# A change to a kernel

A Trainium2 kernel in raw Bass. Each change is traced through the code before it is run; then its result is given, and at the end why.

## The inputs

From the reference program:

~~~python
D_MODEL = 1024
BATCH = 1
SEQ = 256
DEPTH = 2
N_EVEN = (DEPTH + 1) // 2
N_ODD = DEPTH // 2
MLSTM_HEADS = 4
MLSTM_HEAD_DIM = 128
MLSTM_W = MLSTM_HEADS * MLSTM_HEAD_DIM
MLSTM_CHUNK = 128
CONV_K = 4
NSA_HEADS = 8
NSA_GROUPS = 2
NSA_HPG = NSA_HEADS // NSA_GROUPS
NSA_HEAD_DIM = 64
NSA_W = NSA_HEADS * NSA_HEAD_DIM
NSA_KV_W = NSA_GROUPS * NSA_HEAD_DIM
CMP_LEN = 32
CMP_STRIDE = 16
CMP_HIDDEN = 128
SEL_BLOCK = 64
SEL_TOPK = 16
WINDOW = 512
Q_BLOCK = 128
ROPE_THETA = 500000.0
ROPE_DIM = NSA_HEAD_DIM // 4
EVEN_MIX_W = MLSTM_W + NSA_W
MLSTM_SPLITS = (MLSTM_W,) * 5 + (MLSTM_HEADS, MLSTM_HEADS)
NSA_SPLITS = (NSA_W,) + (NSA_KV_W,) * 6 + (3 * NSA_HEADS, NSA_W)
MLSTM_COLS = sum(MLSTM_SPLITS)
NSA_COLS = sum(NSA_SPLITS)
EVEN_IN_COLS = MLSTM_COLS + NSA_COLS
HGRN_HEADS = 8
HGRN_HEAD_DIM = 128
HGRN_W = HGRN_HEADS * HGRN_HEAD_DIM
HGRN_CHUNK = 64
ODD_IN_COLS = 4 * HGRN_W
EPS = 1e-6
NEG = -1e30
N_MIXERS = 3
POOL_WINDOWS = (2, 4, 8, 16)
SGU_CHUNK = 128
def setup_inputs(seed=0):
    out = dict(first_inputs(seed))
    for name, value in second_inputs(seed + 1).items():
        if name != "x":
            out[name + "_2"] = value
    return out
def setup_inputs(seed=0):
    import zlib
    import numpy as np
    out = dict(_drawn_inputs(seed))
    spreads = {}
    factors = {'norm_w': 2.876,
     'mlstm_conv_b': 22.182,
     'mlstm_head_norm': 8.0,
     'nsa_q_norm': 8.0,
     'nsa_k_norm': 8.0,
     'cmp_k_pos': 8.0,
     'cmp_v_pos': 3.764,
     'hgrn_head_norm': 20.189,
     'sgu_ln_g_2': 38.056,
     'sgu_ln_b_2': 200.0,
     'sgu_b_s_2': 26.128,
     'od_b_in': 4.008,
     'ada_b_2': 8.0,
     'norm_mix_g_2': 5.767,
     'norm_mlp_g_2': 8.0,
     'pool_w_2': 2.799,
     'pool_scale_2': 8.0}
    for name, (base, spread) in spreads.items():
        noise = np.random.default_rng([zlib.crc32(name.encode()), seed]).standard_normal(out[name].shape)
        drawn = base * np.exp(spread * noise) if base else spread * noise
        out[name] = __import__('jax').numpy.asarray(drawn.astype(out[name].dtype))
    for name, factor in factors.items():
        out[name] = (out[name] * factor).astype(out[name].dtype)
    return out
~~~

## The kernel

This version passes the check below. Parts that the changes do not touch are left out, as marked.

~~~python
from contextlib import ExitStack
import concourse.bass as bass
from concourse import mybir
F32 = mybir.dt.float32
F32R = mybir.dt.float32r
I32 = mybir.dt.int32
ALU = mybir.AluOpType
ACT = mybir.ActivationFunctionType
AX = mybir.AxisListType.X
P = 128
T = 256
NT = T // P
D = 1024
KT = D // P
CW = 256
EPS = 1e-6
LN_EPS = 1e-5
NEG = -1e30
MH = 4
MW = MH * P
NH, NG, ND = 8, 2, 64
# ... lines 22 to 24 left out
C_NQ = C_GATE + 2 * MH
C_KV = C_NQ + NW_
C_GT = C_KV + 6 * NG * ND
C_NZ = C_GT + 3 * NH
NGATE = 2 * MH + 3 * NH
CMP_LEN, CMP_STRIDE = 32, 16
NCMP = (T - CMP_LEN) // CMP_STRIDE + 1
CPAD = 32
TAPS = 4
HH = 8
LEVELS = 7
FF = 4 * D
FT = FF // P
POOLS = (2, 4, 8, 16)
# ... lines 39 to 45 stand in the diff
    _at += _w
NCST = _at
PA = dict(nw=0, b20=16, bnq=36, bkv=40, bnz=46, cvb=50, mhn=58, qn=62, kn=63, kpos=66, vpos=82)
NA_ROWS = 98
PB = dict(cvw=128, odb=160, lbl=192, hhn=208, fg=216, c=224, psc=232)
# ... lines 51 to 54 left out
HN = HK * CW
# ... lines 56 to 60 left out
def constants():
    import numpy as np
    c = np.zeros((P, NCST), np.float32)
    def put(name, a):
        lo, hi = _c[name]
        c[: a.shape[0], lo:hi] = a.reshape(a.shape[0], hi - lo)
    i = np.arange(P)
# ... lines 68 to 75 stand in the diff
    ok = (np.arange(NCMP) * CMP_STRIDE + CMP_LEN - 1)[None, None] <= t[:, :, None]
    put("mc", np.where(ok, 0.0, NEG).astype(np.float32))
    put("mc01", ok.astype(np.float32))
    half = ND // 8
    prm = np.zeros((P, P), np.float32)
    for g in range(NG):
        for d in range(half):
            prm[g * ND + d + half, g * ND + d] = -1.0
            prm[g * ND + d, g * ND + d + half] = 1.0
    put("prm", prm)
    inv = (np.float32(500000.0) ** (-np.arange(half, dtype=np.float32) / half)).astype(np.float32)
    ang = np.arange(T, dtype=np.float32)[None] * inv[:, None]
    cos, sin = np.ones((P, T), np.float32), np.zeros((P, T), np.float32)
    for g in range(NG):
# ... lines 90 to 95 left out
    sel = np.zeros((MH, MH, P), np.float32)
    for h in range(MH):
        sel[h, h] = 1.0
# ... lines 99 to 104 left out
    lv.append(np.eye(P, dtype=np.float32))
# ... lines 106 to 112 left out
def weight_chunks(A):
# ... lines 114 to 120 left out
    def paired(n, c0):
        for j in range(2):
            hs = []
            for h in range(2):
                parts = []
# ... lines 126 to 195 left out
        for h, parts in enumerate(halves):
# ... lines 197 to 205 left out
def build(nc, A, cst_dram, out_dram):
    ctx = ExitStack()
    with ctx:
        sems = {}
        def S(name):
            if name not in sems:
                sems[name] = ctx.enter_context(nc.semaphore("s_" + name))
            return sems[name]
# ... lines 214 to 229 left out
        rstd = sb("rstd", [P, T])[:, :]
        AR = 20640
        with nc.sbuf_tensor("ar", [P, AR], F32) as ar:
# ... lines 233 to 236 left out
        def K(name):
            lo, hi = _c[name]
            return cst[:, lo:hi]
        idn, one = K("idn"), K("one")
        hx = hT[:, :, PADW:PADW + T]
        sq = hT[:, :, :].rearrange("p b t -> p (b t)")[:, 0:KT * T]
        def cut(at, size, pat=None, **kw):
            v = ar[:, at:at + size]
            return v.rearrange(pat, **kw) if pat else v
        qkp = cut(0, 8 * 259, "p (b t) -> p b t", t=259)
        qkc = cut(2072, 2048, "p (b t) -> p b t", t=T)
# ... lines 248 to 255 stand in the diff
        PT1 = cut(6656, 4096, "p (h y k) -> p h y k", h=NH, y=4)
        PT0 = cut(10752, 2048, "p (h y k) -> p h y k", h=NH, y=2)
        PTc = cut(12800, 512, "p (a g k) -> p a g k", a=NT, g=NG)
        XK = cut(9240, 512, "p (g t) -> p g t", g=NG)
        XV = cut(9752, 512, "p (g t) -> p g t", g=NG)
        kcvc = cut(10264, 512, "p (y t) -> p y t", y=2)
        CR = cut(10776, 960, "p (y m g n) -> p y m g n", y=2, m=16, g=NG)
# ... lines 263 to 268 stand in the diff
        nz = cut(at, 1024); at += 1024
        R = cut(at, 1536 + NCMP); at += 1552
        R2 = cut(at, 1536 + NCMP); at += 1552
        vsw = cut(at, 512, "p (y a n) -> p y a n", y=2, a=NT); at += 512
# ... lines 273 to 275 left out
        hb = cut(0, 2048)
        hk = cut(2048, 2048)
        hq = cut(4096, 2048)
        hz = cut(6144, 2048)
        ht = cut(8192, 2048, "p (a n) -> p a n", a=NT)
        L3 = [cut(10240, 2048), cut(12288, 2048), cut(14336, 2048)]
        ATm = cut(16384, 2048, "p (n j) -> p n j", n=2 * HH)
# ... lines 283 to 289 stand in the diff
        lng = bcb[:, 804:804 + D]
        lnb = cut(16384, 1024)
        bsb = cut(17408, 1024, "p (h t) -> p h t", h=8)
        wsT = cut(18432, 1024, "p (h t) -> p h t", h=8)
        wst = K("lvl").rearrange("p (h t) -> p h t", h=8)
# ... lines 295 to 304 left out
        def small(n):
            smat[0] += n
            assert smat[0] <= 1024
            return sm[:, smat[0] - n:smat[0]]
        gt = small(NT * NGATE).rearrange("p (a n) -> p a n", a=NT)
        acol = small(NT * MH).rearrange("p (a n) -> p a n", a=NT)
        cs = small(KT)
        mx1, mx0, mxc = small(16), small(16), small(16)
        sm1, sm0, smc = small(16), small(16), small(16)
        hk_ = small(NG * NCMP + 2)
        hv_ = small(NG * NCMP + 2)
        hvp = small(NG * 4 * CPAD)
        w2k, w2v = small(ND), small(ND)
        lb, lbt, oml, nodb = small(HH), small(HH), small(HH), small(HH)
# ... lines 319 to 324 stand in the diff
        splits = [x for x in halves if x["split"]]
        chunk_at = {name: i for i, (name, _, _) in enumerate(chunks)}
        landed = [0] * NF
        for x in halves:
            x["slot"] = x["i"] % NF
            landed[x["slot"]] += 16 * len(x["parts"])
# ... lines 331 to 396 left out
        def got(eng, name):
            ahead(eng, name)
            b, n = place[name]
            eng.wait_ge(S(f"full{b}"), n)
            return ps[b]
        def free(ins, name):
            ins.then_inc(S(f"free{place[name][0]}"), 1)
        def done(eng, name):
            ahead(eng, name)
            b, n = place[name]
            eng.wait_ge(S(f"free{b}"), n)
        ahead_of = {}
        def ahead(eng, name):
            for e, f in ahead_of.values():
                if e is eng:
                    f(name)
        block = ctx.enter_context(nc.Block())
        @block.tensor
        def _(pe):
            def begin(name, n=1):
                b = count["unit"] % NBANK
                count["unit"] += 1
                if fills[b]:
                    pe.wait_ge(S(f"free{b}"), fills[b])
                fills[b] += 1
                place[name] = (b, fills[b])
                horizon[name] = 2 * (count["chunk"] + n - 1) + NS if n else 0
                return ps[b]
            def end(ins, name):
                ins.then_inc(S(f"full{place[name][0]}"), 1)
            mm = pe.matmul
            def chunk(name, product, last, k_tiles=HK, w=CW, first=None):
                assert chunk_at[name] == count["chunk"], name
                count["chunk"] += 1
                for h in range(2):
                    x = halves[2 * chunk_at[name] + h]
                    if x["split"]:
                        pe.wait_ge(S("wl" + x["low"]), x["low_n"])
                        hi = wh[:, x["sslot"], :].rearrange("p (k n) -> p k n", n=w)
                        lo = wl[:, x["sslot"], :].rearrange("p (k n) -> p k n", n=w)
                    else:
                        pe.wait_ge(S(f"w{x['slot']}"), x["landed"])
                        hi = lo = wf[:, x["slot"], :].rearrange("p (k n) -> p k n", n=w)
# ... lines 440 to 458 left out
            def feat(name, sem=None, at=0):
                o = begin(name)
                def product(hi, lo, k):
                    if sem and k % 2 == 0:
                        pe.wait_ge(sem, at + k // 2 + 1)
                    for j in range(2):
                        c = slice(j * P, (j + 1) * P)
                        ins = three(o[:, j * T:(j + 1) * T], hi[:, c], lo[:, c], hh[:, k, :], hl[:, k, :],
                                    k == 0 and j == 0, k == KT - 1)
                    return ins
                end(chunk(name, product, name), name)
            def tok(name, c0=0, n=CW, sem=None):
                o = begin(name)
                def product(hi, lo, k):
                    if sem and k % 2 == 0:
                        pe.wait_ge(sem, k // 2 + 1)
                    for a in range(NT):
                        t = slice(a * P, (a + 1) * P)
                        ins = three(o[:, a * n:(a + 1) * n], hh[:, k, t], hl[:, k, t], hi[:, c0:c0 + n],
                                    lo[:, c0:c0 + n], k == 0 and a == 0, k == KT - 1)
                    return ins
                end(chunk(name, product, name), name)
# ... lines 481 to 490 left out
            def sumsq(n):
                o = begin(f"ss{n}")
                for k in range(KT):
                    if k % 2 == 0:
                        pe.wait_ge(S("sq"), 4 * n + k // 2 + 1)
# ... lines 496 to 513 left out
            def vectors(i, sem, n):
                pe.wait_ge(S(sem), 16 * DMAS[sem])
# ... lines 516 to 536 left out
            pe.wait_ge(S("arow"), 1)
            o = begin("aT")
            for a in range(NT):
                ins = pe.transpose(o[:, a * MH:(a + 1) * MH], arow[:, a * P:(a + 1) * P], idn[0:MH, 0:MH])
            end(ins, "aT")
            def spread_rows(nm, row, sem):
                pe.wait_ge(S("ld_cst"), 16)
                pe.wait_ge(S(sem), 1)
                for i in range(2):
                    o = begin(f"{nm}{i}")
                    for j in range(2):
                        h = 2 * i + j
                        ins = mm(o[:, j * T:(j + 1) * T], K("sel")[0:MH, h * P:(h + 1) * P], row, start=True, stop=True)
# ... lines 550 to 563 stand in the diff
                mm(o[:, 0:T], qkc[:, MH + h, 0:P], qkc[:, h, :], start=True, stop=True)
                ins = mm(o[:, T:T + P], qkc[:, MH + h, P:T], qkc[:, h, P:T], start=True, stop=True)
                end(ins, f"st{h}")
            o = begin("hid")
            pe.wait_ge(S("CR"), 8)
            for y, n in enumerate(("cmp_k_w1", "cmp_v_w1")):
                def product(w, _, m):
                    return mm(o[:, y * 32:y * 32 + 2 * NCMP], w, CR[:, y, m, :, :], start=(m == 0), stop=(m == 15))
                ins = chunk(n, product, "hid" if y else None, 2 * HK, P)
            end(ins, "hid")
# ... lines 574 to 590 stand in the diff
            for g in range(NG):
                mm(o[g * ND:(g + 1) * ND, 0:NCMP], w2k, hk_[:, g * NCMP:(g + 1) * NCMP], start=True, stop=True)
            pe.wait_ge(S("hvp"), 1)
# ... lines 594 to 600 stand in the diff
            feat("o1")
            ada(0, 2)
# ... lines 603 to 613 stand in the diff
            pe.wait_ge(S("rope"), 1)
            for i in range(4):
                o = begin(f"s0_{i}")
                for j in range(2):
                    hd = 2 * i + j
                    g, b = hd // NR, hd % NR
                    gs = slice(g * ND, (g + 1) * ND)
                    for y in range(2):
                        c = (2 * j + y) * P
                        ins = mm(o[:, c:c + P], R[gs, b * T:b * T + P], R[gs, (4 + y) * T:(4 + y) * T + P],
                                 start=True, stop=True)
                end(ins, f"s0_{i}")
            pe.wait_ge(S("ropec"), 1)
            for g in range(NG):
                o = begin(f"sc{g}")
                gs = slice(g * ND, (g + 1) * ND)
                for a in range(NT):
                    for b in range(NR):
                        c = (a * NR + b) * NCMP
                        ins = mm(o[:, c:c + NCMP], R[gs, b * T + a * P:b * T + (a + 1) * P], R[gs, 1536:1536 + NCMP],
                                 start=True, stop=True)
                end(ins, f"sc{g}")
            for hd in range(NH):
                g, b = hd // NR, hd % NR
                gs = slice(g * ND, (g + 1) * ND)
                o = begin(f"s1_{hd}")
                for y in range(2):
                    ins = mm(o[:, y * T:(y + 1) * T], R[gs, b * T + P:b * T + T], R[gs, (4 + y) * T:(5 + y) * T],
# ... lines 642 to 647 stand in the diff
            pe.wait_ge(S("P0"), 1)
            for i in range(4):
                o = begin(f"t0_{i}")
                for j in range(4):
                    ins = pe.transpose(o[:, j * P:(j + 1) * P], P0[:, 2 * i + j // 2, j % 2, :], idn)
                end(ins, f"t0_{i}")
            pe.wait_ge(S("Pc"), 1)
            o = begin("tc")
            for j in range(4):
                ins = pe.transpose(o[:, j * P:(j + 1) * P],
                                   Pc[:, j // 2, 4 * (j % 2):4 * (j % 2) + 4, :].rearrange("p h n -> p (h n)"), idn)
            end(ins, "tc")
            pe.wait_ge(S("P1"), 1)
            for hd in range(NH):
                o = begin(f"t1_{hd}")
# ... lines 663 to 669 left out
            for i in range(2):
                o = begin(f"av{i}")
                for j in range(2):
                    b = 2 * i + j
                    for g in range(NG):
                        hd = g * NR + b
                        gs = slice(g * ND, (g + 1) * ND)
                        for a in range(NT):
                            dst = o[gs, j * T + a * P:j * T + (a + 1) * P]
# ... lines 679 to 712 left out
            for l in range(LEVELS + 1):
                level(l)
                if l < 4:
                    feat(f"hz{l}")
# ... lines 717 to 722 left out
            for i in range(4):
                o = begin(f"ho{i}")
                for j in range(2):
                    h = 2 * i + j
                    v0, v1 = ht[:, 0, h * P:(h + 1) * P], ht[:, 1, h * P:(h + 1) * P]
                    mm(o[:, j * T:j * T + P], v0, ATm[:, 2 * h, :], start=True, stop=True)
# ... lines 729 to 738 stand in the diff
            for g in range(4):
                begin(f"pw{g}")
            def product(w, _, n):
                g, k = n // 2, n % 2
# ... lines 743 to 745 left out
                for j in range(2):
                    ins = mm(ps[b][:, j * T:(j + 1) * T], w[:, j * P:(j + 1) * P], pl[:, n, :],
                             start=(k == 0 and j == 0), stop=(k == 1), skip_group_check=True)
                if k == 1 and g < 3:
                    end(ins, f"pw{g}")
                return ins
            end(chunk("pool", product, "pw3", first="pw1"), "pw3")
# ... lines 753 to 786 left out
            for j in range(4, 8):
                tok(f"si{j}", sem=S("hp4") if j == 4 else None)
# ... lines 789 to 843 left out
        BV, BVS, BVW, BG, BF, BI = 0, 512, 640, 768, 800, 804
# ... lines 845 to 861 left out
        def _(sp):
# ... lines 863 to 866 left out
            for dst, src in loads["ld_A"]:
                sp.dma_start(dst, src).then_inc(S("ld_A"), 16)
            na = 0
            for kind, x in items:
                if kind == "w" and x["i"] == NF:
                    for nm in ("ld_B", "ld_C", "ld_b", "ld_m"):
                        for dst, src in loads[nm]:
                            sp.dma_start(dst, src).then_inc(S(nm), 16)
# ... lines 875 to 895 left out
        def _(g):
            ahead_of["P"] = (g, lambda name: keep("P", g, name))
            def full(name):
                ahead(g, name)
                b, n = place[name]
                g.wait_ge(S(f"full{b}"), n)
# ... lines 902 to 905 left out
            g.wait_ge(S("ET"), 1)
            g.wait_ge(S("ld_cst"), 16)
            tri = K("tri").unsqueeze(1).broadcast_to([P, MH, P])
            g.tensor_tensor(ET[:, :, 0:P], ET[:, :, 0:P], tri, ALU.mult).then_inc(S("ETm"), 1)
            g.tensor_tensor(ET[:, :, T:T + P], ET[:, :, T:T + P], tri, ALU.mult).then_inc(S("ETm"), 1)
# ... lines 911 to 932 left out
            for dst, src in loads["ld_s"]:
                g.dma_start(dst, src).then_inc(S("ld_s"), 16)
# ... lines 935 to 951 left out
        def _(act):
            ahead_of["A"] = (act, lambda name: keep("A", act, name))
            chain = [0]
            def A_(out, in_, f=ACT.Identity, **kw):
                return act.activation(out, in_, f, **kw)
# ... lines 957 to 960 left out
            def pc(c):
                return par[:, c:c + 1]
            def flat(v):
                return v.rearrange("p b t -> p (b t)")
            def roots(names, dst, n):
                for i, nm in enumerate(names):
                    free(A_(dst[:, i * n:(i + 1) * n], got(act, nm)[:, 0:n], ACT.Sqrt, bias=EPS), nm)
            def norm(n, prev, shift=None):
                A_(early, one[:, 0:1], ACT.Sqrt)
                for i in range(4):
                    if n:
                        done(act, f"{prev}{i}")
                    A_(sq[:, i * 512:(i + 1) * 512], flat(xT[:, 2 * i:2 * i + 2, :]),
                       ACT.Square).then_inc(S("sq"), 1)
# ... lines 975 to 977 left out
                for q in range(4):
# ... lines 979 to 981 left out
                    else:
                        l, c = shift
                        for k in (2 * q, 2 * q + 1):
                            ins = A_(hx[:, k, :] if n == 2 else hh[:, k, :], hx[:, k, :],
                                     bias=mod[:, l, c + k:c + k + 1])
                    ins.then_inc(S(f"hh{n}"), 1)
            def parts(src, at, sem, before):
                ahead(act, before)
                act.wait_ge(*sem)
                A_(flat(hh[:, at:at + 2, :]), src, ACT.Copy).then_inc(S("yh"), 1)
# ... lines 992 to 996 left out
            def whole(name, dst, f=ACT.Identity, n=512):
                free(A_(dst, got(act, name)[:, 0:n], f), name)
# ... lines 999 to 1006 left out
            A_(cs, par[:, PB["c"]:PB["c"] + KT], ACT.Silu).then_inc(S("cs"), 1)
# ... lines 1008 to 1017 left out
            step(A_(erow, trow, ACT.Exp, scale=-1.0))
            A_(erow, erow, ACT.Ln, bias=1.0).then_inc(S("lnf"), 1)
            for i in range(2):
                both(f"nq{i}", lambda j: R[:, (2 * i + j) * T:(2 * i + j + 1) * T], ACT.Identity,
                     lambda j: pc(PA["bnq"] + 2 * i + j))
            ahead(act, "ksvs")
            act.wait_ge(S("conv"), 1)
            A_(flat(qkc), flat(qkc), ACT.Silu).then_inc(S("qkc"), 1)
            ahead(act, "kwvw")
            act.wait_ge(S("bg"), 1)
            A_(erow, trow, ACT.Exp, scale=-1.0).then_inc(S("erow"), 1)
            done(act, "nq1")
            done(act, "ksvs")
            done(act, "kwvw")
            A_(sq[:, 0:1536], R[:, 0:1536], ACT.Square).then_inc(S("sqR"), 1)
# ... lines 1033 to 1041 stand in the diff
            def gate(nm, i):
                t, f, c = dict(o=(og, ACT.Sigmoid, PA["b20"] + 12), z=(zg, ACT.Silu, PA["b20"] + 16),
# ... lines 1044 to 1057 stand in the diff
                    gate("nz", 0)
                ahead(act, ("s0_3", "sc1", "nz0")[i])
                act.wait_ge(S("smax"), i + 1)
                v = v[:, :, :, 0:NCMP] if i == 1 else v
                A_(v, v, ACT.Exp).then_inc(S("sexp"), 1)
            gate("nz", 1)
            for i in range(4):
                whole(f"t0_{i}", PT0[:, 2 * i:2 * i + 2, :, :].rearrange("p h y k -> p (h y k)"))
            whole("tc", PTc.rearrange("p a g k -> p (a g k)"))
            for h in range(0, NH, 2):
                whole(f"t1_{h}", PT1[:, h, :, :].rearrange("p y k -> p (y k)"))
            for i in range(2):
                parts(og[:, i * 512:(i + 1) * 512], 2 * i, (S("yA"), 1), "nz1")
# ... lines 1071 to 1086 left out
            A_(hb2, hb, ACT.Ln).then_inc(S("hln"), 1)
            for i in range(4):
                both(f"qp{i}", lambda j: hq[:, (2 * i + j) * T:(2 * i + j + 1) * T], ACT.Silu,
                     lambda j: pc(PB["odb"] + 16 + 2 * i + j))
            for i in range(4):
                done(act, f"iv{i}")
            for l in range(LEVELS + 1):
                ahead(act, "dg_3" if l < 3 else f"lv{l - 3}_3")
                act.wait_ge(S("LE"), l + 1)
                A_(L3[l % 3], L3[l % 3], ACT.Exp).then_inc(S("LX"), 1)
                if 1 <= l <= 4:
                    both(f"hz{l - 1}", lambda j: hz[:, (2 * l - 2 + j) * T:(2 * l - 1 + j) * T], ACT.Silu,
                         lambda j: pc(PB["odb"] + 24 + 2 * l - 2 + j))
            for i in range(2):
                whole(f"lv7_{i}", AT2[:, 4 * i:4 * i + 4, :].rearrange("p h j -> p (h j)"))
            for i in range(4):
# ... lines 1103 to 1111 stand in the diff
                def copy(j):
                    done(act, f"w1_{l}_{j}")
                    A_(flat(h1h[:, 2 * j:2 * j + 2, :]), r2[j % 2], ACT.Copy).then_inc(S("h1h"), 1)
                for j in range(FF // CW):
                    o = got(act, f"w1_{l}_{j}")
# ... lines 1117 to 1121 left out
                copy(FF // CW - 1)
            mlp(0, "pw")
            norm(4, "w2_0_", (1, 0))
            for j in range(4):
                o = got(act, f"si{4 + j}")
# ... lines 1127 to 1129 left out
            for a in range(NT):
                act.wait_ge(S("xc"), a + 1)
                A_(sq[:, a * D:(a + 1) * D], xc[:, a, :], ACT.Square, accum_out=vr[:, a:a + 1]).then_inc(S("vr"), 1)
            act.wait_ge(S("vr"), NT)
            A_(vr, vr, ACT.Sqrt, scale=1.0 / D, bias=LN_EPS).then_inc(S("vs"), 1)
            for j in range(1, 4):
                whole(f"si{j}", flat(uT[:, 2 * j:2 * j + 2, :]), ACT.Gelu)
            for i in range(4):
                parts(flat(xc)[:, i * 512:(i + 1) * 512], 2 * i, (S("yS"), i + 1), f"mx{i}")
            mlp(1, "so")
            norm(6, "w2_1_")
            for i in (0, 2):
                whole(f"f{i}", ot[:, i // 2, (i % 2) * 512:(i % 2 + 1) * 512])
        @block.vector
        def _(dve):
            ahead_of["V"] = (dve, lambda name: keep("V", dve, name))
            chain = [0]
            def V(ins):
                chain[0] += 1
                ins.then_inc(S("v"), 1)
                dve.wait_ge(S("v"), chain[0])
            def pc(c):
# ... lines 1152 to 1163 stand in the diff
                    ins.then_inc(S(f"hs{n}"), 1)
                scale(0)
                scale(1)
                for q in range(4):
                    if n not in (2, 6):
# ... lines 1169 to 1171 left out
                        else:
                            l, c = shift
                            for k in (2 * q, 2 * q + 1):
                                ins = stt(hl[:, k, :], hx[:, k, :], mod[:, l, c + k:c + k + 1], hh[:, k, :], ADD, SUB)
# ... lines 1176 to 1179 left out
            def parts(src, at):
                yparts[0] += 1
                dve.wait_ge(S("yh"), yparts[0])
                tt(hl[:, at:at + 2, :].rearrange("p b t -> p (b t)"), src,
                   hh[:, at:at + 2, :].rearrange("p b t -> p (b t)"), SUB).then_inc(S("yp"), 1)
# ... lines 1185 to 1207 left out
            l0, l1 = par[:, PB["lbl"]:PB["lbl"] + HH], par[:, PB["lbl"] + HH:PB["lbl"] + 2 * HH]
            V(tt(lbt, l0, l1, MAX))
            tt(lb, l0, lbt, SUB)
            tt(oml, l1, lbt, SUB).then_inc(S("lbx"), 1)
            ts(nodb, par[:, PB["odb"]:PB["odb"] + HH], -1.0, None, MUL).then_inc(S("ndb"), 1)
# ... lines 1213 to 1218 left out
            tt(gt[:, :, MH:2 * MH], gt[:, :, MH:2 * MH],
               bcb[:, BF:BF + MH].unsqueeze(1).broadcast_to([P, NT, MH]), ADD).then_inc(S("gt"), 1)
# ... lines 1221 to 1225 left out
            def tokens(name, dst, c0, b0, n, last=True):
                o = got(dve, name)
                ins = tt(dst, o[:, c0:c0 + NT * n].rearrange("p (a n) -> p a n", a=NT),
                         bcb[:, b0:b0 + n].unsqueeze(1).broadcast_to([P, NT, n]), ADD)
                free(ins, name)
            free(dve.tensor_copy(ifrow, got(dve, "gtT")[0:MH, :]), "gtT")
            done(dve, "gtT")
            stt(trow, frow, -1.0, frow, MUL, MAX).then_inc(S("absf"), 1)
# ... lines 1234 to 1236 left out
            for tap in range(TAPS):
# ... lines 1238 to 1247 left out
                if tap == 1:
# ... lines 1249 to 1253 left out
                    tt(arow, irow, brow, SUB).then_inc(S("arow"), 1)
                    dve.wait_ge(S("arow"), 1)
                    dve.tensor_tensor_scan(grow, orow, arow, 0.0, MUL, MAX).then_inc(S("grow"), 1)
                    dve.wait_ge(S("grow"), 1)
                    tt(trow, brow, grow, ADD).then_inc(S("bg"), 1)
# ... lines 1259 to 1272 left out
            for y in range(2):
                ins = ts(kcvc[:, y, :], o[:, y * T:(y + 1) * T], pc(PA["bkv"] + y), None, ADD)
            free(ins, "kcvc")
            done(dve, "kcvc")
            for y, X in enumerate((XK, XV)):
                for g in range(NG):
                    src = kcvc[g * ND:(g + 1) * ND, y, :]
                    dve.tensor_copy(X[0:ND, g, :], src)
                    ins = dve.tensor_copy(X[ND:P, g, 0:T - 1], src[:, 1:T])
            V(ins)
            for y, (X, pos) in enumerate(((XK, PA["kpos"]), (XV, PA["vpos"]))):
                for g in range(NG):
                    xv = X[:, g, :].rearrange("p (n s) -> p s n", s=CMP_STRIDE)
                    for u in range(2):
                        tt(CR[:, y, 8 * u:8 * u + 8, g, :], xv[:, 0:CMP_STRIDE:2, u:u + NCMP],
# ... lines 1288 to 1299 stand in the diff
                     f"st{h}")
            done(dve, "hid")
            hv4 = hvp.rearrange("p (g i n) -> p g i n", g=NG, i=4)
            for g in range(NG):
# ... lines 1304 to 1317 stand in the diff
            free(dve.tensor_copy(VC, o[:, 64:64 + P]), "cmp2")
            done(dve, "cmp2")
            tt(sq[:, kc], R[:, kc], R[:, kc], MUL).then_inc(S("sqc"), 1)
            for i in range(4):
                ins = ts(VC4[:, i, :], VC, K("rg")[:, i:i + 1], None, MUL)
            ins.then_inc(S("VC4"), 1)
            for i in range(3):
                free(tt(R[:, i * 512:(i + 1) * 512].rearrange("p (b t) -> p b t", t=T),
                        got(dve, f"pr{i}")[:, :].rearrange("p (b t) -> p b t", t=T),
                        K("sin").unsqueeze(1).broadcast_to([P, 2, T]), MUL), f"pr{i}")
            r6 = R2[:, 0:1536].rearrange("p (b t) -> p b t", t=T)
# ... lines 1329 to 1347 stand in the diff
            pcv = Pc[:, :, :, 0:NCMP]
            g3 = gt[:, :, 8:NGATE].rearrange("p a (h c) -> p a h c", c=3)
            sets = [(v, mx.rearrange("p (a b) -> p a b", a=sh[1]), su.rearrange("p (a b) -> p a b", a=sh[1]), gv, sh)
                    for v, mx, su, gv, sh in ((P0, mx0, sm0, g3[:, 0, :, 1:3], [P, NH, 2, P]),
                                              (pcv, mxc, smc, g3[:, :, :, 0], [P, NT, NH, NCMP]),
                                              (P1, mx1, sm1, g3[:, 1, :, 1:3], [P, NH, 2, T]))]
            def less_max(i):
                v, mx, _, _, sh = sets[i]
                V(dve.tensor_reduce(mx, v, AX, MAX))
                tt(v, v, mx.unsqueeze(3).broadcast_to(sh), SUB).then_inc(S("smax"), 1)
            def weigh(i, before):
                v, _, su, gv, sh = sets[i]
                ahead(dve, before)
# ... lines 1361 to 1372 left out
            for g in range(NG):
                hs = slice(g * NR, (g + 1) * NR)
                o = got(dve, f"sc{g}")
                free(tt(pcv[:, :, hs, :], o[:, 0:NT * NR * NCMP].rearrange("p (a h n) -> p a h n", a=NT, h=NR),
                        mc[:, :, hs, :], ADD), f"sc{g}")
# ... lines 1378 to 1381 left out
            for h in range(NH):
                free(tt(P1[:, h, :, :], got(dve, f"s1_{h}")[:, :].rearrange("p (y k) -> p y k", y=2),
                        m1.unsqueeze(1).broadcast_to([P, 2, T]), ADD), f"s1_{h}")
            for h in range(NH):
                done(dve, f"s1_{h}")
            less_max(2)
# ... lines 1388 to 1393 stand in the diff
            tt(og, R2[:, 0:1024], og, MUL).then_inc(S("yA"), 1)
            for h in range(1, NH, 2):
                free(dve.tensor_copy(PT1[:, h, :, :].rearrange("p y k -> p (y k)"), got(dve, f"t1_{h}")[:, :]),
                     f"t1_{h}")
            done(dve, "nz1")
            for i in range(2):
                parts(og[:, i * 512:(i + 1) * 512], 2 * i)
            for i in range(2):
                n = nz[:, i * 512:(i + 1) * 512]
                free(tt(n, got(dve, f"av{i}")[:, :], n, MUL), f"av{i}")
                parts(n, MH + 2 * i)
# ... lines 1405 to 1445 left out
            def pick(name, l, i):
                if l == LEVELS:
                    return free(dve.copy_predicated(ATm[:, 4 * i:4 * i + 4, :], lmask(l),
                                                    got(dve, name)[:, :].rearrange("p (n j) -> p n j", n=4)), name)
                done(dve, f"lv{l - 1}_{i}" if l else f"dg_{i}")
                free(dve.copy_predicated(ATm[:, 4 * i:4 * i + 4, :], lmask(l),
                                         got(dve, name)[:, :].rearrange("p (n j) -> p n j", n=4)), name)
# ... lines 1453 to 1455 left out
                pick(f"dg_{i}", LEVELS, i)
            exponents(2)
            for l in range(LEVELS):
                for i in range(4):
# ... lines 1460 to 1477 stand in the diff
            norm(2, lambda k: A1[0][:, k:k + 1])
            dve.wait_ge(S("hh2"), 4)
            dve.wait_ge(S("zero"), 3)
            W = PADW + T
# ... lines 1482 to 1485 left out
            for g, win in enumerate(POOLS):
                s = (s2, s4)[g % 2][:, 2 * g:2 * g + 2, PADW:W]
                V(tt(s[:, :, 0:PADW], s[:, :, 0:PADW],
                     K("prc")[:, g * PADW:(g + 1) * PADW].unsqueeze(1).broadcast_to([P, 2, PADW]), MUL))
                stt(pl[:, 2 * g:2 * g + 2, :], s, 1.0 / win, hx[:, 2 * g:2 * g + 2, :], MUL, SUB)\
# ... lines 1491 to 1569 left out
~~~

## The check

Each version is built for the chip and then run in the instruction-level simulator with its race detector on. The run must end, and the outputs must be finite and agree with the reference within bounds. A version can fail by a data race, a semaphore race, a deadlock, NaN or inf, wrong values, a read of memory that it has not written, or a refusal by the build. The simulator fills memory that was never written with NaN and refuses most reads of bytes that still belong to an earlier tile. The race detector takes semaphore waits and drains, with what follows from them, as order. Queue order serves between TensorE's matmuls and transposes, except in the row-tile case below; on another engine it does not order a compute instruction's write after an earlier compute instruction's read, whatever the distance. It also counts as data races, when nothing orders them, two engines on one PSUM bank and 32-partition quadrant, reads included; two matmuls from different row tiles of one tiling mode into one bank and quadrant; and two Pool instructions in which different Q7 cores both read or both write the same 16 partitions, the cores being counted from each operand's start partition. A wait on an engine's compute instruction covers its earlier compute instructions. Most reads of SBUF or PSUM bytes last written under another tensor's name are refused, padding included.

## Change 1, to the kernel above

~~~diff
--- before.py
+++ after.py
@@ -39,7 +39,8 @@
 PADW = 16
 _c = {}
 _at = 0
-for _n, _w in (("idn", P), ("one", P), ("mD", P), ("mP", P), ("m64", P), ("m1", T), ("mc", NT * NCMP), ("mc01", NT * NCMP),
+for _n, _w in (("idn", P), ("one", P), ("mD", P), ("m64", P), ("row1", 2 * MH - 1), ("rowP", 2 * MH - 1),
+               ("rowQ", 22), ("selQ", 6 * P), ("m1", T), ("mc", NT * NCMP), ("mc01", NT * NCMP),
                ("prm", P), ("cos", T), ("sin", T), ("tri", P), ("sel", MH * P), ("lvl", (LEVELS + 1) * P),
                ("prc", len(POOLS) * PADW), ("rg", 4)):
     _c[_n] = (_at, _at + _w)
@@ -68,8 +69,19 @@
     put("idn", np.eye(P, dtype=np.float32))
     put("one", np.ones((P, P), np.float32))
     put("mD", np.full((P, P), 1 / D, np.float32))
-    put("mP", np.full((P, P), 1 / P, np.float32))
     put("m64", (i[:, None] // ND == i[None] // ND).astype(np.float32) / ND)
+    for n, v in (("row1", 1.0), ("rowP", 1 / P)):
+        a = np.zeros((P, 2 * MH - 1), np.float32)
+        a[:, MH - 1] = v
+        put(n, a)
+    a = np.zeros((P, 22), np.float32)
+    a[:ND, 10] = a[ND:, 11] = 1 / ND
+    put("rowQ", a)
+    a = np.zeros((12, 6, NG, ND), np.float32)
+    for b in range(6):
+        for g in range(NG):
+            a[2 * b + g, b, g] = 1.0
+    put("selQ", a)
     tri = np.where(i[None] <= i[:, None], 0.0, NEG).astype(np.float32)
     put("m1", np.concatenate([np.zeros((P, P), np.float32), tri], 1))
     t = np.arange(T).reshape(NT, P).T
@@ -248,8 +260,8 @@
         vtok = cut(4120, 1024, "p (a n) -> p a n", a=NT)
         ET = cut(5144, 1536, "p (h n) -> p h n", h=MH)
         ST = cut(6680, 1536, "p (h n) -> p h n", h=MH)
-        emrb = cut(8216, 1024)
-        hm = cut(0, 1024)
+        denb = cut(8216, 1024)
+        hm = cut(9240, 1024)
         P1 = cut(0, 4096, "p (h y k) -> p h y k", h=NH, y=2)
         P0 = cut(4096, 2048, "p (h y k) -> p h y k", h=NH, y=2)
         Pc = cut(6144, 512, "p (a h n) -> p a h n", a=NT, h=NH)
@@ -263,6 +275,7 @@
         irow, frow, brow, arow, erow, trow = [ar[0:MH, 11736 + i * T:11736 + (i + 1) * T] for i in range(6)]
         ifrow = ar[0:MH, 11736:11736 + 2 * T]
         grow, orow = irow, frow
+        drow, hrow = brow, arow
         at = 13312
         og = cut(at, 1024); at += 1024
         zg = cut(at, 1024); at += 1024
@@ -283,7 +296,7 @@
         AT2 = cut(18432, 1024, "p (h j) -> p h j", h=HH)
         hb2 = L3[0]
         rst = L3[1]
-        hO, hR = L3[0], L3[1]
+        hO = L3[0]
         h1h, h1l = [t[:, :].rearrange("p (f t) -> p f t", t=T) for t in h1s]
         rl = [sq[:, 0:512], sq[:, 512:1024]]
         r2 = [sq[:, 1024:1536], sq[:, 1536:2048]]
@@ -319,6 +332,8 @@
         A1 = [small(KT), small(KT), small(KT), small(KT)]
         gsc = small(KT)
         early = small(1)
+        qrow = small(T)[0:12, :]
+        oroot = ar[0:MH, 19456:19456 + 2 * T]
         mu, vr = small(NT), small(NT)
         chunks, items = stream(A)
         halves = [x for kind, x in items if kind == "w"]
@@ -550,14 +565,22 @@
                     end(ins, f"{nm}{i}")
             spread_rows("gb", grow, "grow")
             feat("kcvc")
-            spread_rows("em", erow, "erow")
             tok("v0")
             ada(0, 1)
             pe.wait_ge(S("sqR"), 1)
+            o = begin("rs")
+            for b in range(6):
+                ins = mm(o[0:12, 0:T], K("rowQ")[:, 10 - 2 * b:22 - 2 * b], sq[:, b * T:(b + 1) * T],
+                         start=(b == 0), stop=(b == 5))
+            end(ins, "rs")
+            tok("v1")
+            pe.wait_ge(S("qrow"), 1)
             for i in range(3):
-                o = begin(f"rs{i}")
-                end(mm(o[:, :], K("m64"), sq[:, i * 512:(i + 1) * 512], start=True, stop=True), f"rs{i}")
-            tok("v1")
+                o = begin(f"rb{i}")
+                for j in range(2):
+                    b = 2 * i + j
+                    ins = mm(o[:, j * T:(j + 1) * T], K("selQ")[0:12, b * P:(b + 1) * P], qrow, start=True, stop=True)
+                end(ins, f"rb{i}")
             pe.wait_ge(S("qkc"), 1)
             for h in range(MH):
                 o = begin(f"st{h}")
@@ -574,17 +597,12 @@
             feat("o0")
             done(pe, "v1")
             done(pe, "st3")
-            for nm in ("nm", "dn"):
-                for i in range(2):
-                    o = begin(f"{nm}{i}")
-                    for j in range(2):
-                        h = 2 * i + j
-                        l0 = vtok[:, 0, h * P:(h + 1) * P] if nm == "nm" else one
-                        l1 = vtok[:, 1, h * P:(h + 1) * P] if nm == "nm" else one
-                        mm(o[:, j * T:(j + 1) * T], l0, ST[:, h, 0:T], start=True, stop=True)
-                        ins = mm(o[:, j * T + P:(j + 1) * T], l1, ST[:, h, T:T + P], start=False, stop=True,
-                                 skip_group_check=True)
-                    end(ins, f"{nm}{i}")
+            o = begin("dn")
+            for h in range(MH):
+                w = K("row1")[:, MH - 1 - h:2 * MH - 1 - h]
+                mm(o[0:MH, 0:T], w, ST[:, h, 0:T], start=(h == 0), stop=False, skip_group_check=True)
+                ins = mm(o[0:MH, P:T], w, ST[:, h, T:T + P], start=False, stop=(h == MH - 1), skip_group_check=True)
+            end(ins, "dn")
             o = begin("cmp2")
             pe.wait_ge(S("ld_m"), 16 * DMAS["ld_m"])
             done(pe, "hid")
@@ -594,7 +612,8 @@
             for g in range(NG):
                 ins = mm(o[:, 64 + g * ND:64 + (g + 1) * ND], hvp[:, g * P:(g + 1) * P], w2v, start=True, stop=True)
             end(ins, "cmp2")
-            pe.wait_ge(S("Rn"), 1)
+            for i in range(3):
+                done(pe, f"rb{i}")
             for i in range(3):
                 o = begin(f"pr{i}")
                 end(mm(o[:, :], K("prm"), R2[:, i * 512:(i + 1) * 512], start=True, stop=True), f"pr{i}")
@@ -603,11 +622,22 @@
             pe.wait_ge(S("sqc"), 1)
             o = begin("rsc")
             end(mm(o[:, 0:NCMP], K("m64"), sq[:, 1536:1536 + NCMP], start=True, stop=True), "rsc")
+            spread_rows("dr", drow, "drow")
+            for i in range(2):
+                o = begin(f"nm{i}")
+                for j in range(2):
+                    h = 2 * i + j
+                    mm(o[:, j * T:(j + 1) * T], vtok[:, 0, h * P:(h + 1) * P], ST[:, h, 0:T], start=True, stop=True)
+                    ins = mm(o[:, j * T + P:(j + 1) * T], vtok[:, 1, h * P:(h + 1) * P], ST[:, h, T:T + P],
+                             start=False, stop=True, skip_group_check=True)
+                end(ins, f"nm{i}")
+            feat("z0")
             pe.wait_ge(S("sqh"), 1)
-            for i in range(2):
-                o = begin(f"hr{i}")
-                end(mm(o[:, :], K("mP"), sq[:, i * 512:(i + 1) * 512], start=True, stop=True), f"hr{i}")
-            feat("z0")
+            o = begin("hr")
+            for h in range(MH):
+                ins = mm(o[0:MH, 0:T], K("rowP")[:, MH - 1 - h:2 * MH - 1 - h], sq[:, h * T:(h + 1) * T],
+                         start=(h == 0), stop=(h == MH - 1))
+            end(ins, "hr")
             pe.wait_ge(S("Rnc"), 1)
             o = begin("prc")
             end(mm(o[:, 0:NCMP], K("prm"), R2[:, 1536:1536 + NCMP], start=True, stop=True), "prc")
@@ -642,6 +672,7 @@
                              start=True, stop=True)
                 end(ins, f"s1_{hd}")
             feat("z1")
+            spread_rows("hb", hrow, "hrow")
             feat("nz0")
             feat("nz1")
             ada(0, 3)
@@ -729,10 +760,22 @@
                     mm(o[:, j * T + P:(j + 1) * T], v0, AT2[:, h, :], start=True, stop=False)
                     ins = mm(o[:, j * T + P:(j + 1) * T], v1, ATm[:, 2 * h + 1, :], start=False, stop=True)
                 end(ins, f"ho{i}")
-            for i in range(4):
-                pe.wait_ge(S("sqo"), i + 1)
-                o = begin(f"or{i}")
-                end(mm(o[:, :], K("mP"), sq[:, i * 512:(i + 1) * 512], start=True, stop=True), f"or{i}")
+            o = begin("or")
+            for h in range(HH):
+                if h % 2 == 0:
+                    pe.wait_ge(S("sqo"), h // 2 + 1)
+                y, r = h // MH, MH - 1 - h % MH
+                ins = mm(o[0:MH, y * T:(y + 1) * T], K("rowP")[:, r:r + MH], sq[:, h * T:(h + 1) * T],
+                         start=(h == 0), stop=(h % MH == MH - 1), skip_group_check=True)
+            end(ins, "or")
+            pe.wait_ge(S("orow"), 1)
+            for i in range(4):
+                o = begin(f"ob{i}")
+                for j in range(2):
+                    y, r = (2 * i + j) // MH, (2 * i + j) % MH
+                    ins = mm(o[:, j * T:(j + 1) * T], K("sel")[0:MH, r * P:(r + 1) * P], oroot[:, y * T:(y + 1) * T],
+                             start=True, stop=True)
+                end(ins, f"ob{i}")
             for j in range(4):
                 feat(f"oo{j}", S("yp"), 4)
             sumsq(2)
@@ -1033,9 +1076,7 @@
             done(act, "gb1")
             e2 = flat(ET)
             A_(e2, e2, ACT.Exp, scale=-1.0).then_inc(S("ET"), 1)
-            for i in range(2):
-                whole(f"em{i}", emrb[:, i * 512:(i + 1) * 512])
-            roots(["rs0", "rs1", "rs2"], R2[:, 0:1536], 512)
+            free(A_(qrow, got(act, "rs")[0:12, 0:T], ACT.Sqrt, bias=EPS), "rs")
             o = got(act, "hid")
             A_(hk_[:, 0:2 * NCMP], o[:, 0:2 * NCMP], ACT.Gelu_apprx_tanh)
             free(A_(hv_[:, 0:2 * NCMP], o[:, 32:32 + 2 * NCMP], ACT.Gelu_apprx_tanh), "hid")
@@ -1044,14 +1085,15 @@
                                nz=(nz, ACT.Silu, PA["bnz"]))[nm]
                 both(f"{nm}{i}", lambda j: t[:, (2 * i + j) * T:(2 * i + j + 1) * T], f, lambda j: pc(c + 2 * i + j))
             gate("o", 0)
+            free(A_(drow, got(act, "dn")[0:MH, 0:T], ACT.Abs), "dn")
+            gate("o", 1)
             for i in range(2):
-                whole(f"dn{i}", e2[:, i * 512:(i + 1) * 512], ACT.Abs)
+                whole(f"dr{i}", denb[:, i * 512:(i + 1) * 512])
+            roots(["rsc"], R2[:, 1536:1536 + NCMP], NCMP)
             done(act, "nm1")
             A_(sq[:, 0:1024], hm, ACT.Square).then_inc(S("sqh"), 1)
-            gate("o", 1)
-            roots(["rsc"], R2[:, 1536:1536 + NCMP], NCMP)
-            roots(["hr0", "hr1"], e2[:, 0:1024], 512)
             gate("z", 0)
+            free(A_(hrow, got(act, "hr")[0:MH, 0:T], ACT.Sqrt, bias=EPS), "hr")
             for i, v in enumerate((P0, Pc, P1)):
                 if i == 2:
                     gate("z", 1)
@@ -1103,9 +1145,9 @@
                 whole(f"ho{i}", hO[:, i * 512:(i + 1) * 512])
                 done(act, f"ho{i}")
                 A_(sq[:, i * 512:(i + 1) * 512], hO[:, i * 512:(i + 1) * 512], ACT.Square).then_inc(S("sqo"), 1)
-            roots([f"or{i}" for i in range(4)], hR, 512)
-            for i in range(4):
-                parts(hO[:, i * 512:(i + 1) * 512], 2 * i, (S("yH"), i + 1), "or3")
+            free(A_(oroot, got(act, "or")[0:MH, :], ACT.Sqrt, bias=EPS), "or")
+            for i in range(4):
+                parts(hO[:, i * 512:(i + 1) * 512], 2 * i, (S("yH"), i + 1), "ob3")
             norm(2, "oo", (0, 0))
             def mlp(l, prev):
                 norm(3 + 2 * l, prev, (l, 24))
@@ -1152,12 +1194,15 @@
                 return par[:, c:c + 1]
             ts, tt, stt = dve.tensor_scalar, dve.tensor_tensor, dve.scalar_tensor_tensor
             MUL, ADD, SUB, MAX = ALU.mult, ALU.add, ALU.subtract, ALU.max
-            def inverse(names, dst):
-                for nm in names:
-                    done(dve, nm)
-                V(dve.reciprocal(dst, dst))
+            def inverse(name, dst, sem=None):
+                done(dve, name)
+                ins = dve.reciprocal(dst, dst)
+                if sem:
+                    ins.then_inc(S(sem), 1)
+                else:
+                    V(ins)
             def norm(n, gain, shift=None):
-                inverse([f"ss{n}"], rstd)
+                inverse(f"ss{n}", rstd)
                 def scale(q):
                     for k in (2 * q, 2 * q + 1):
                         ins = stt(hx[:, k, :], xT[:, k, :], gain(k), rstd, MUL, MUL)
@@ -1288,12 +1333,16 @@
                            par[:, pos + 8 * u:pos + 8 * u + 8].unsqueeze(2).broadcast_to([P, 8, NCMP]),
                            ADD).then_inc(S("CR"), 1)
             tokens("v0", vtok[:, :, 0:CW], 0, BV, CW)
-            inverse(["rs0", "rs1", "rs2"], R2[:, 0:1536])
+            inverse("rs", qrow, "qrow")
+            tokens("v1", vtok[:, :, CW:2 * CW], 0, BV + CW, CW)
             done(dve, "nq1")
-            for lo, hi, c in ((0, 1024, PA["qn"]), (1024, 1280, PA["kn"] + 1), (1280, 1536, PA["kn"] + 2)):
-                ins = stt(R2[:, lo:hi], R[:, lo:hi], pc(c), R2[:, lo:hi], MUL, MUL)
-            ins.then_inc(S("Rn"), 1)
-            tokens("v1", vtok[:, :, CW:2 * CW], 0, BV + CW, CW)
+            for i in range(3):
+                o = got(dve, f"rb{i}")
+                for j in range(2):
+                    b = 2 * i + j
+                    ins = stt(R2[:, b * T:(b + 1) * T], R[:, b * T:(b + 1) * T], pc(PA["qn"] if b < 4 else PA["kn"] + b - 3),
+                              o[:, j * T:(j + 1) * T], MUL, MUL)
+                free(ins, f"rb{i}")
             dve.wait_ge(S("ETm"), 2)
             for h in range(MH):
                 free(stt(ST[:, h, :], got(dve, f"st{h}")[:, 0:T + P], float(P) ** -0.5, ET[:, h, :], MUL, MUL),
@@ -1304,14 +1353,10 @@
                 ins = dve.tensor_copy(hv4[:, g, :, 0:NCMP],
                                       hv_[:, g * NCMP:(g + 1) * NCMP].unsqueeze(1).broadcast_to([P, 4, NCMP]))
             ins.then_inc(S("hvp"), 1)
-            den = ET.rearrange("p h n -> p (h n)")[:, 0:1024]
-            done(dve, "dn1")
-            done(dve, "em1")
-            V(tt(den, den, emrb, MAX))
-            V(dve.reciprocal(den, den))
-            for i in range(2):
-                free(tt(hm[:, i * 512:(i + 1) * 512], got(dve, f"nm{i}")[:, :], den[:, i * 512:(i + 1) * 512], MUL),
-                     f"nm{i}")
+            done(dve, "dn")
+            dve.wait_ge(S("erow"), 1)
+            V(tt(drow, drow, erow, MAX))
+            dve.reciprocal(drow, drow).then_inc(S("drow"), 1)
             kc = slice(1536, 1536 + NCMP)
             o = got(dve, "cmp2")
             dve.tensor_copy(R[:, kc], o[:, 0:NCMP])
@@ -1329,19 +1374,18 @@
             V(tt(r6, r6, K("cos").unsqueeze(1).broadcast_to([P, 6, T]), MUL))
             done(dve, "pr2")
             tt(R[:, 0:1536], R[:, 0:1536], R2[:, 0:1536], ADD).then_inc(S("rope"), 1)
-            inverse(["rsc"], R2[:, kc])
+            for i in range(2):
+                done(dve, f"dr{i}")
+                free(tt(hm[:, i * 512:(i + 1) * 512], got(dve, f"nm{i}")[:, :], denb[:, i * 512:(i + 1) * 512], MUL),
+                     f"nm{i}")
+            inverse("rsc", R2[:, kc])
             stt(R2[:, kc], R[:, kc], pc(PA["kn"]), R2[:, kc], MUL, MUL).then_inc(S("Rnc"), 1)
             ends = slice(CMP_LEN - 1, T, CMP_STRIDE)
             free(tt(R[:, kc], got(dve, "prc")[:, 0:NCMP], K("sin")[:, ends], MUL), "prc")
             V(tt(R2[:, kc], R2[:, kc], K("cos")[:, ends], MUL))
             done(dve, "prc")
             tt(R[:, kc], R[:, kc], R2[:, kc], ADD).then_inc(S("ropec"), 1)
-            dve.wait_ge(S("rope"), 1)
-            inverse(["hr0", "hr1"], den)
-            for h in range(MH):
-                s = slice(h * T, (h + 1) * T)
-                ins = stt(R2[:, s], hm[:, s], pc(PA["mhn"] + h), den[:, s], MUL, MUL)
-            V(ins)
+            inverse("hr", hrow, "hrow")
             m1 = K("m1")
             mc = K("mc").rearrange("p (a n) -> p a n", a=NT).unsqueeze(2).broadcast_to([P, NT, NH, NCMP])
             mc01 = K("mc01").rearrange("p (a n) -> p a n", a=NT).unsqueeze(2).broadcast_to([P, NT, NH, NCMP])
@@ -1388,6 +1432,13 @@
             dve.wait_ge(S("gsig"), 1)
             weigh(0, "z1")
             weigh(1, "z1")
+            for h in range(MH):
+                s = slice(h * T, (h + 1) * T)
+                o = got(dve, f"hb{h // 2}")
+                ins = stt(R2[:, s], hm[:, s], pc(PA["mhn"] + h), o[:, (h % 2) * T:(h % 2 + 1) * T], MUL, MUL)
+                if h % 2:
+                    free(ins, f"hb{h // 2}")
+            done(dve, "hb1")
             weigh(2, "nz0")
             ahead(dve, "nz1")
             dve.wait_ge(S("oz"), 1)
@@ -1460,18 +1511,20 @@
                     pick(f"lv{l}_{i}", l, i)
                 if l + 3 <= LEVELS:
                     exponents(l + 3)
-            inverse([f"or{i}" for i in range(4)], hR)
+            inverse("or", oroot, "orow")
             done(dve, "hz3")
             for i in range(4):
+                o = got(dve, f"ob{i}")
                 for h in (2 * i, 2 * i + 1):
                     s = slice(h * T, (h + 1) * T)
-                    ins = stt(hO[:, s], hO[:, s], pc(PB["hhn"] + h), hR[:, s], MUL, MUL)
-                V(ins)
+                    ins = stt(hO[:, s], hO[:, s], pc(PB["hhn"] + h), o[:, (h % 2) * T:(h % 2 + 1) * T], MUL, MUL)
+                free(ins, f"ob{i}")
+                done(dve, f"ob{i}")
                 s = slice(i * 512, (i + 1) * 512)
                 tt(hO[:, s], hO[:, s], hz[:, s], MUL).then_inc(S("yH"), 1)
             for i in range(4):
                 parts(hO[:, i * 512:(i + 1) * 512], 2 * i)
-            ahead(dve, "or3")
+            ahead(dve, "ob3")
             modulation(0)
             residual("oo")
             done(dve, "oo3")
~~~

### Trace

1. The diff in order.
- Constants: `mP` goes; `row1`, `rowP`, `rowQ`, `selQ` come in.
- Layout: `hm` moves to `cut(9240, 1024)`, `emrb` becomes `denb` at 8216; `drow, hrow = brow, arow`; `hR` goes; `qrow` (small) and `oroot` (ar 19456) are new.
- PE: `em`, `rs0..2`, `dn0/1`, `hr0/1`, `or0..3` become `rs`+`rb0..2`, `dn`+`dr0/1`, `hr`+`hb0/1`, `or`+`ob0..3`. `nm` moves after `rsc`; the pr matmuls wait `done(pe, rb)` in place of `Rn`.
- ACT: row roots, `drow` Abs, `denb` copy.
- DVE: `inverse` takes one name and an optional semaphore; multiplies read PSUM; the mlstm head norm moves behind `weigh(1)`; `wait_ge(S("rope"),1)` goes.

2. Do the constants fit `put`? `rowQ` has columns 10 and 11 set. For b=0 the slice is 10:22, so rows 0 and 1; b=3 gives 4:16, rows 6 and 7; b=5 gives 0:12, rows 10 and 11. `selQ` is (12,6,2,64), reshaped to 12 by 768 = `6 * P`; row 2b+g feeds output partitions 64g to 64g+63 of block b. `row1` column 3 with slice 3-h:7-h lands on row h, for h=0 (3:7) and h=3 (0:4). All match.

3. Space. `small`: 64+8+8+48+48+32+32+256+128+32+32+8+1 = 697, plus 256 and 4 = 957, under the 1024 assert if the counter starts at 0 (its setup is left out). The constants grow by 804-128 = 676 words, 2704 bytes per partition. The whole SBUF total cannot be formed from the printed lines.

4. Accumulation flags. `rs` writes one region six times, start at b=0 only. `dn` h=0 starts on 0:T; every write to P:T has `start=False` and adds, since the bits there are set. Keys 0..127 go to all queries and `ST[:, h, T:T+P]` to queries 128..255, as in `nm`. For `or`, h=4 writes columns 256:512 with no start: the Trainium skill's PSUM page says the first start cleared the bits of the whole bank in that quadrant, so h=4 overwrites and 5..7 add. Right.

5. Does `hm` at 9240..10263 hit live data? XK is 9240..9751, XV 9752..10263. Their last readers are the `CR` adds on DVE. Queue order does not cover the later write, but `V(tt(drow, drow, erow, MAX))` waits on a later DVE instruction and so covers them. `kcvc` starts at 10264, outside.

6. `hm` is now read after the scores exist. P1 is 0..4095, P0 4096..6143, Pc 6144..6655: clear. PT1 is 6656..10751 and does overlap. Its first writers take `got` of `t1_h`, which PE issues after `wait_ge(S("P1"), 1)`; `weigh(2)` follows `done(dve, "hb1")`. So the last `hm` read precedes. ACT's Square read precedes `hr`, hence `hrow`, hence `hb`.

7. `nm` later: vtok 4120..5143 and ST 6680..8215 must survive. P0 is first written from `s0`, whose PE units follow `nm`; `got` on them covers it. Nothing of P1 touches either. PT1 comes later still.

8. Rows. `drow` is brow (12248). Its DVE readers end at the `bg` add and ACT waited on `bg`, so the Abs is ordered. DVE waits `done(dve,"dn")` and `erow`, maximises under V, then the reciprocal raises `drow`; PE waits 1. `hrow` is arow (12504): the `aT` transposes and the scan are covered by later waits. PT0 (10752..12799) covers both rows, but its writers wait on `t0`, which PE issues after the `hb` matmuls. erow (12760..) is read before PTc is written, by the same chain.

9. Are the numbers the same? `denb` receives the broadcast reciprocal, and `hm = nm * denb`; before, nm times 1/max(|dn|, em). The `rb` gains are b<4 qn, b=4 kn+1, b=5 kn+2, as the old ranges. `hb` reads block h//2, half h%2. For `ob`, h=5 has y=1, r=1, columns 256:512 of `ob2`, which DVE reads as h%2=1. Same values.

10. Removed waits. `Rn` is replaced by `done` of all three `rb`, and each `free` hangs on the second stt, so R2 is complete. Does losing the `rope` wait leave R2 exposed? The add reads R2 0:1536; the next writes there are the `hb` products, after V in `inverse("rsc")` and others. PE's pr reads were awaited through `got`. `og` reads R2 after `done(dve,"hb1")`. Closed.

11. `oroot` is 19456..19967: AT2 and wsT both end at 19456. The even-phase vsw overlaps, but its readers are long past. ACT writes, `done(dve,"or")`, reciprocal, `orow`, PE waits 1. The declarations left out cannot be checked against it. Each hO product is followed by `done(dve, ob{i})` before hO is read again.

12. Cycles? DVE: v0, rs, v1, rb, st, dn, cmp2, pr, dr/nm, rsc, prc, hr. ACT: rs, hid, o0, dn, o1, dr, rsc, then `done nm1`, z0, hr. PE: rs, v1, rb, st, hid, o0, dn, cmp2, pr, o1, rsc, dr, nm, z0, hr, prc. `dr` needs `drow`, which DVE gives before cmp2. rsc's root precedes ACT's nm1 wait; hr needs `sqh` after nm, and DVE meets hr only after prc. No backward edge.

13. Banks later: units s1_0..7, z1, hb0, hb1, nz0, nz1. Assuming a ring of eight, z1 would reuse s1_0, hb0 s1_1, nz0 s1_3, all freed by DVE before `less_max(2)`, which waits on no ACT unit. A later unit reuses hb0's bank; DVE frees hb before `weigh(2)` and needs no t0 first. The `ada` bank handling is left out. Chunk order is unchanged (v0, v1, hid, o0, o1, z0, z1), so the `chunk_at` assert holds. Each operand is on ACT, DVE or PE, with one PSUM input per DVE instruction.

14. Weighing: no printed line fails. The riskiest new access is the `hm` read behind the score writes, under PT1's range; the `P1` wait after `done(dve, "hb1")` closes it. The residue is SBUF room and unseen users of the new ranges or semaphore names. The forecast is a pass.

Verdict before the run: it passes the check (chance of passing: 80 in 100).

### Result

The version passed the check.

## Why change 1 passed

A near version failed with a data race:

~~~text
RaceCondition: Single-core race (core 0)
READ(ar) without proper synchronization with prior op WRITE(ar) which is Activation instruction #92, but this READ is only synchronized with Activation instructions through #89.
Prior Instruction I-8487 : ACT Activation wait:S[s_smax]>=3 out=[dt.float32@ar_set:[[20640, 128], [1, 4096]]] in=[dt.float32@ar_set:[[20640, 128], [1, 4096]], 0, 1, 0] func=ActivationFunctionType.Exp  update:S[s_sexp]++1
[cut]
~~~

From that version to this one:

~~~diff
--- before.py
+++ after.py
@@ -262,5 +262,5 @@
         ST = cut(6680, 1536, "p (h n) -> p h n", h=MH)
         denb = cut(8216, 1024)
-        hm = cut(0, 1024)
+        hm = cut(9240, 1024)
         P1 = cut(0, 4096, "p (h y k) -> p h y k", h=NH, y=2)
         P0 = cut(4096, 2048, "p (h y k) -> p h y k", h=NH, y=2)
~~~

The change moves the head norm's last read of `hm` from before the score adds to between `weigh(1, "z1")` and `weigh(2, "nz0")`. By then P1 holds scores in words 0 to 4095 of `ar`, and ACT's third `A_(v, v, ACT.Exp)`, released by `smax` reaching 3, rewrites them. DVE waits on `hb` there, not on that Exp. `hm = cut(9240, 1024)` keeps the read in words 9240 to 10263, clear of P1, P0 and Pc.

The near version differs only in `hm = cut(0, 1024)`. Its message names the ACT Exp waiting `S[s_smax]>=3` with 4096 words at the start of `ar`, which is P1; the unsynchronised read is likely the `stt` that reads `hm[:, s]`. The score adds into P1 would also have overwritten `hm`; that effect was not run separately.

The new place is free in time. XK and XV, at 9240 to 10263, are last read by the `CR` adds, and `V(tt(drow, drow, erow, MAX))` waits on a later DVE instruction before `hm` is written. PT1, 6656 to 10751, is filled from `t1` units, which PE issues after `pe.wait_ge(S("P1"), 1)`. The deciding rule, from the check and the message, is that a read must be ordered against another engine's write to the same bytes.

On a chip. No chip run of this version is shown, and a pass in the simulator leaves that open.

The trace in hindsight. The forecast was right. Steps 5 and 6 decided it: the old tenants of words 9240 to 10263 are finished, and the late `hm` read lies outside P1. Step 6 assumed that `weigh(2)` is what raises `P1`, though its body is left out. Step 13 took "a ring of eight" with `NBANK` and the `ada` banks unprinted. Step 3 left the SBUF total open and assumed that the `small` counter starts at 0. Step 11 left unseen declarations unchecked. The pass settles these doubts for the build and simulator only.

To carry over. When a change delays the last read of a buffer carved out of a shared arena, compare its word range with every view written in the added interval, by other engines too, and then check both the previous and the next tenants of its new place.
